# A change to a kernel

A Trainium2 kernel in Tile for eight cores. Each change is traced through the code before it is run; then its result is given, and at the end why.

## The inputs

From the reference program:

~~~python
D_MODEL = 1024
BATCH = 1
SEQ = 512
DEPTH = 2
CHUNK = 64
Q_BLOCK = 128
EPS = 1e-6
NEG_INF = -1e30
A_HEADS = 8
A_HEAD_DIM = 64
B_HEADS = 8
B_NOPE = 64
B_ROPE = 32
B_V = 64
B_Q_LORA = 384
B_KV_LORA = 256
ROPE_THETA = 10000.0
C_HEADS = 8
C_HEAD_DIM = 64
C_LEFT_CHUNKS = 8
C_BAND = (C_LEFT_CHUNKS + 1) * CHUNK
REL_CLIP = 256
N_BRANCH = 3
BRANCH_WIDTH = 512
D_FF = 4 * D_MODEL
A_W = A_HEADS * A_HEAD_DIM
C_W = C_HEADS * C_HEAD_DIM
B_QUP = B_HEADS * (B_NOPE + B_ROPE)
B_KVUP = B_HEADS * (B_NOPE + B_V)
IN_SIZES = (A_W, A_W, A_W, A_HEADS, B_Q_LORA, B_KV_LORA, B_ROPE, C_W, C_W, C_W, N_BRANCH * D_MODEL)
IN_WIDTH = sum(IN_SIZES)
kernel_name = "hybrid_fox_mla_chunkrel_gated_encoder"
_drawn_inputs = setup_float32
def setup_float32(seed: int = 0) -> dict:
    key = jax.random.key(0)
    ks = jax.random.split(key, 20)
    f32 = jnp.float32
    def nrm(k, shape, fan_in, gain=1.0):
        return jax.random.normal(k, shape, f32) * (gain * fan_in ** -0.5)
    def gain(k, shape):
        return 1.0 + 0.02 * jax.random.normal(k, shape, f32)
    res = (2 * DEPTH) ** -0.5
    return {
        "x": jax.random.normal(ks[0], (BATCH, SEQ, D_MODEL), f32),
        "norm_mix": gain(ks[1], (DEPTH, D_MODEL)),
        "w_in": nrm(ks[2], (DEPTH, D_MODEL, IN_WIDTH), D_MODEL),
        "b_forget": jax.random.uniform(ks[3], (DEPTH, A_HEADS), f32, 1.0, 4.0),
        "b_gate": 0.1 * jax.random.normal(ks[4], (DEPTH, N_BRANCH * D_MODEL), f32),
        "qk_norm_a": gain(ks[5], (DEPTH, 2, A_HEAD_DIM)),
        "mla_q_norm": gain(ks[6], (DEPTH, B_Q_LORA)),
        "mla_kv_norm": gain(ks[7], (DEPTH, B_KV_LORA)),
        "w_q_up": nrm(ks[8], (DEPTH, B_Q_LORA, B_QUP), B_Q_LORA),
        "w_kv_up": nrm(ks[9], (DEPTH, B_KV_LORA, B_KVUP), B_KV_LORA),
        "qk_norm_b_nope": gain(ks[10], (DEPTH, 2, B_NOPE)),
        "qk_norm_b_rope": gain(ks[11], (DEPTH, 2, B_ROPE)),
        "qk_norm_c": gain(ks[12], (DEPTH, 2, C_HEAD_DIM)),
        "rel_bias": 0.1 * jax.random.normal(ks[13], (DEPTH, C_HEADS, 2 * REL_CLIP + 1), f32),
        "w_branch": nrm(ks[14], (DEPTH, N_BRANCH, BRANCH_WIDTH, D_MODEL), BRANCH_WIDTH),
        "w_out": nrm(ks[15], (DEPTH, D_MODEL, D_MODEL), D_MODEL, res),
        "norm_ffn": gain(ks[16], (DEPTH, D_MODEL)),
        "w_ff1": nrm(ks[17], (DEPTH, D_MODEL, D_FF), D_MODEL),
        "w_ff2": nrm(ks[18], (DEPTH, D_FF, D_MODEL), D_FF, res),
    }
def setup_float32(seed=0):
    import zlib
    import numpy as np
    out = dict(_drawn_inputs(seed))
    spreads = {}
    factors = {'norm_mix': 8.0,
     'b_gate': 8.0,
     'qk_norm_a': 8.0,
     'mla_q_norm': 8.0,
     'mla_kv_norm': 8.0,
     'qk_norm_b_nope': 8.0,
     'qk_norm_b_rope': 8.0,
     'qk_norm_c': 8.0,
     'rel_bias': 8.0,
     'norm_ffn': 3.528}
    for name, (base, spread) in spreads.items():
        noise = np.random.default_rng([zlib.crc32(name.encode()), seed]).standard_normal(out[name].shape)
        drawn = base * np.exp(spread * noise) if base else spread * noise
        out[name] = __import__('jax').numpy.asarray(drawn.astype(out[name].dtype))
    for name, factor in factors.items():
        out[name] = (out[name] * factor).astype(out[name].dtype)
    return out
def setup_inputs():
    return {k: jnp.asarray(v).astype(jnp.bfloat16) for k, v in setup_float32(0).items()}
~~~

## The kernel

This version passes the check below. Parts that the changes do not touch are left out, as marked.

~~~python
import numpy as np
import ml_dtypes
from concourse import mybir, bass
BF = mybir.dt.bfloat16
F32 = mybir.dt.float32
H16 = mybir.dt.float16
F32R = mybir.dt.float32r
AF = mybir.ActivationFunctionType
OP = mybir.AluOpType
AX = mybir.AxisListType
ALL = ("core_a", "core_b", "hbm")
GROUPS = [list(range(8))]
EPS = 1e-6
ORDER = "S0 n3 q0 g0 M0 n0 n1 q1 X0 k0 n2 S1 D0 T0 a0 S2 E0 F0 M1 g1 M2 X1 D1 X2 S3 T1 M3 a1 V0 D2 X3 S4 F1 E1 S5 Y0 D3 T2 M5 V1 F2 E2 M4 V2 Y1 T3 X4 g2 Y2 E3 X5 D4 D5 T4 V3 E4 Y3 a2 T5 V4 E5 Y4 V5 Y5 w4 P0 P1"
NEG = -1e30
OFF_QA, OFF_KA, OFF_VA, OFF_FA = 0, 512, 1024, 1536
OFF_QC, OFF_KC, OFF_VC, OFF_GL = 2216, 2728, 3240, 3752
def input_shard_spec():
    return {
        "x": (None, ALL, None),
        "w_q_up": (None, None, ALL),
        "w_kv_up": (None, None, ALL),
        "rel_bias": (None, ALL, None),
        "w_ff1": (None, None, ALL),
        "w_ff2": (None, ALL, None),
    }
def _constants():
    i = np.arange(128)
    ident = np.eye(128, dtype=np.float32)
    ones = np.ones((128, 128), np.float32)
    blk64 = np.where((i[:, None] // 64) == (i[None, :] // 64), 1.0 / 64, 0.0)
    bq = np.zeros((128, 128))
    bq[:64, :64] = 1.0 / 64
    bq[64:96, 64:] = 1.0 / 32
    bk = np.zeros((128, 128))
    bk[:64, :64] = 1.0 / 64
    bkr = np.zeros((128, 128))
    bkr[:32, :] = 1.0 / 32
    flip = ident[::-1].copy()
    mcaus = np.where(i[:, None] <= i[None, :], 0.0, NEG)
    mchunk = np.where((i[:, None] // 64) <= (i[None, :] // 64), 0.0, NEG)
    tri = (i[:, None] <= i[None, :]).astype(np.float32)
    sel = (i[:, None] % 32 == i[None, :]).astype(np.float32)
    mats = np.stack([ident, ones, bkr, blk64, bq, bk, flip, mcaus, mchunk, sel], 1)
    inv = 10000.0 ** (-np.arange(16, dtype=np.float32) / 16)
    ang = np.arange(512, dtype=np.float32)[:, None] * inv[None, :].astype(np.float32)
    cos, sin = np.cos(ang).T, np.sin(ang).T
    tab = np.concatenate([cos, cos, -sin, sin], 0).astype(np.float32)
    return mats.reshape(128, -1).astype(ml_dtypes.bfloat16), tab
def kernel(tc, ins, outs):
    nc = tc.nc
# ... lines 52 to 54 left out
    bext = nc.dram_tensor("bext", [2, 768], BF)
    out = outs[0][0]
    with tc.sbuf_pool(name="cst", bufs=1) as cst, tc.sbuf_pool(name="w2", bufs=1) as w2, \
            tc.sbuf_pool(name="w1", bufs=1) as w1, tc.sbuf_pool(name="act", bufs=1) as act, \
            tc.sbuf_pool(name="wk", bufs=2) as wk, tc.sbuf_pool(name="wp", bufs=4) as wp, \
            tc.sbuf_pool(name="sm", bufs=4) as sm, \
            tc.psum_pool(name="pmm", bufs=1) as pmm, tc.psum_pool(name="psc", bufs=4) as psc, \
# ... lines 62 to 65 left out
        V, A, P, T = nc.vector, nc.scalar, nc.gpsimd, nc.tensor
# ... lines 67 to 69 left out
        def sync_dep(i, d, why):
            tc.add_manual_dep(i.ins, d.ins.name, mybir.DependencyInfo(mybir.DependencyClass.Sync, mybir.DependencyReason.DATA), reason=why)
        def wdma(out, in_):
            i = nc.sync.dma_start(out=out, in_=in_)
            for d in (gate[0], chain[-lim[0]] if len(chain) >= lim[0] else None):
                if d is not None:
                    sync_dep(i, d, "load order")
            chain.append(i)
        A.preload_act_table_set("natural_log_exp_and_others")
        POOLS = {"m": (pmm, "mm"), "s": (psc, "s"), "t": (pst, "t"), "y": (py, "y")}
        def ps(kind, shape=(128, 512)):
            pool, nm = POOLS[kind]
            return pool.tile(list(shape), F32, name=nm)
        def gather(dsts, srcs, **kw):
            with tc.collective(replica_groups=GROUPS, shared_outs=list(dsts), sems=len(dsts)) as cc:
                incs = [cc.remote_dma_broadcast_einops(d, s, remote_sem=m, **kw) for d, s, m in zip(dsts, srcs, cc.sems)]
                for d, n, m in zip(dsts, incs, cc.sems):
                    cc.wait_inc(m, n, acquire=[d])
        xin = act.tile([64, 1024], BF, name="xin")
        dma(out=xin[:], in_=ins["x"][0])
        md = mats_d[:].rearrange("p (a b) -> p a b", a=10)
        matsa = cst.tile([128, 2, 128], BF, name="matsa")
        dma(out=matsa[:], in_=md[:, 0:2, :])
        gm = cst.tile([16, 128], BF, name="gm")
        dma(out=gm[:], in_=ins["norm_mix"][:].rearrange("l (c p) -> (l c) p", p=128))
        ident, ones = matsa[:, 0, :], matsa[:, 1, :]
        mats = cst.tile([128, 7, 128], BF, name="mats")
        bkr, flip, mcaus, mchunk = mats[:, 0, :], mats[:, 4, :], mats[:, 5, :], mats[:, 6, :]
        gr = cst.tile([48, 128], BF, name="gr")
        grm_ = cst.tile([36, 128], BF, name="grm_")
        V.memset(grm_[:], 0.0)
        grb = cst.tile([6, 128], BF, name="grb")
        grf = cst.tile([16, 128], BF, name="grf")
        V.memset(gr[:], 0.0)
        bfg = cst.tile([128, 2], BF, name="bfg")
        selc = cst.tile([128, 1], BF, name="selc")
        rmr = cst.tile([128, 3, 128], F32R, name="rmr")
        blk64, bq, bk = [rmr[:, a, :] for a in range(3)]
        umat = cst.tile([128, 512], BF, name="umat")
        V.memset(umat[:], 1.0)
        V.memset(bfg[:], 0.0)
        tabo = cst.tile([64, 64], F32, name="tabo")
        tab = cst.tile([128, 512], F32, name="tab")
        gtab = cst.tile([128, 512], F32, name="gtab")
        V.memset(tab[0:64, :], 1.0)
        tts = [cst.tile([128, 512], BF, name=f"tt{l}") for l in range(2)]
        def load_gains(part):
            if part == 0:
                dma(out=gr[26:30, 0:64], in_=ins["qk_norm_a"][:].rearrange("l i d -> (l i) d"))
                dma(out=gr[26:30, 64:128], in_=ins["qk_norm_c"][:].rearrange("l i d -> (l i) d"))
            else:
                dma(out=grm_[0:6, :], in_=ins["mla_q_norm"][:].rearrange("l (c p) -> (l c) p", p=128))
                dma(out=grm_[6:10, :], in_=ins["mla_kv_norm"][:].rearrange("l (c p) -> (l c) p", p=128))
                dma(out=grm_[32:36, 0:64], in_=ins["qk_norm_b_nope"][:].rearrange("l i d -> (l i) d"))
                dma(out=grm_[32:36, 64:96], in_=ins["qk_norm_b_rope"][:].rearrange("l i d -> (l i) d"))
        def load_bg():
            dma(out=grf[:], in_=ins["norm_ffn"][:].rearrange("l (c p) -> (l c) p", p=128))
            for l in range(2):
                dma(out=grb[3 * l:3 * l + 3, :], in_=ins["b_gate"][l, bass.ds(pid * 384, 384)].rearrange("(j p) -> j p", p=128))
        def load_consts():
            dma(out=bext[:, 0:513], in_=ins["rel_bias"][:, 0, :])
            dma(out=bext[:, 513:768], in_=ins["rel_bias"][:, 0, 512:513].to_broadcast([2, 255]))
            dma(out=tab[64:128, :], in_=tab_d[:])
            for l in range(2):
                dma(out=tts[l][:], in_=bass.AP(bext[:].tensor, l * 768 + 129, [[1, 128], [1, 512]]))
        def load_lora(l, w, a=0, b=4):
            wi = ins["w_in"][l].rearrange("(k p) n -> p k n", p=128)
            if a == 0:
                w["lo"] = w2.tile([128, 8, 720], BF, name="wlo")
            for h in range(a, b):
                wdma(w["lo"][:, 2 * h:2 * h + 2, 0:680], wi[:, 2 * h:2 * h + 2, OFF_FA:OFF_FA + 680])
        def load_qkv(l, w, names):
            wi = ins["w_in"][l].rearrange("(k p) n -> p k n", p=128)
            offs = {"q": (OFF_QA, OFF_QC), "k": (OFF_KA, OFF_KC), "v": (OFF_VA, OFF_VC)}
            for nm in names:
                oa, oc = offs[nm]
                t = w2.tile([128, 8, 128], BF, name="w" + nm)
                wdma(t[:, :, 0:64], wi[:, :, bass.ds(pid * 64 + oa, 64)])
                wdma(t[:, :, 64:128], wi[:, :, bass.ds(pid * 64 + oc, 64)])
                w[nm] = t
        def load_up(l, w):
            wi = ins["w_in"][l].rearrange("(k p) n -> p k n", p=128)
            qu = ins["w_q_up"][l].rearrange("(k p) n -> p k n", p=128)
            w["qu"] = w2.tile([128, 3, 128], BF, name="wqu")
            wdma(w["qu"][:, :, 0:96], qu)
            wdma(w["qu"][:, :, 96:112], qu[:, :, 80:96])
            wdma(w["qu"][:, :, 112:128], qu[:, :, 64:80])
            w["kvu"] = w2.tile([128, 2, 128], BF, name="wkvu")
            wdma(w["kvu"][:], ins["w_kv_up"][l].rearrange("(k p) n -> p k n", p=128))
            w["g"] = w2.tile([128, 8, 384], BF, name="wg")
            for h in range(4):
                wdma(w["g"][:, 2 * h:2 * h + 2], wi[:, 2 * h:2 * h + 2, bass.ds(pid * 384 + OFF_GL, 384)])
        def load_mid(l, w):
            wb = ins["w_branch"][l]
            w["ac"] = w1.tile([128, 8, 1024], BF, name="wac")
# ... lines 165 to 167 left out
            w["b"] = w1.tile([128, 4, 1024], BF, name="wb")
# ... lines 169 to 172 left out
            w["o"] = w1.tile([128, 8, 1024], BF, name="wo")
# ... lines 174 to 176 left out
            w["f1"] = w2.tile([128, 8, 512], BF, name="wf1")
            f1 = ins["w_ff1"][l].rearrange("(k p) n -> p k n", p=128)
            w["f2"] = w2.tile([128, 4, 1024], BF, name="wf2")
# ... lines 180 to 184 left out
        W = [{}, None]
# ... lines 186 to 191 left out
        xT = act.tile([128, 8, 64], F32, name="xT")
# ... lines 193 to 195 left out
        G = cst.tile([128, 56], F32, name="G")
# ... lines 197 to 199 left out
        epst = cst.tile([128, 1], F32, name="epst")
        V.memset(epst[:], EPS)
        onest = cst.tile([128, 1], F32, name="onest")
        V.memset(onest[:], 1.0)
        gq = cst.tile([128, 4], F32, name="gq")
        hbg = cst.tile([128, 6], F32, name="hbg")
        nbf = cst.tile([128, 2], F32, name="nbf")
        onef = cst.tile([128, 128], F32R, name="onef")
        cumr = cst.tile([128, 512], F32R, name="cumr")
        def make_gains():
            gp = ps("t", (128, 4))
            T.matmul(gp[:], gr[0:30], ident[0:30, 26:30], start=True, stop=True)
            V.tensor_copy(G[:, 42:46], gp[:])
            for l in range(2):
                V.tensor_scalar_mul(gq[:, 2 * l:2 * l + 1], G[:, 42 + 2 * l:43 + 2 * l], 0.125)
        def make_gains_b():
            V.tensor_copy(grm_[32:36, 96:112], grm_[32:36, 80:96])
            V.tensor_copy(grm_[32:36, 112:128], grm_[32:36, 64:80])
            gp = ps("t", (128, 36))
            T.matmul(gp[:], grm_[:], ident[0:36, 0:36], start=True, stop=True)
            V.tensor_copy(G[:, 32:42], gp[:, 0:10])
            V.tensor_copy(G[:, 46:50], gp[:, 32:36])
            for l in range(2):
                V.tensor_scalar_mul(gq[:, 2 * l + 1:2 * l + 2], G[:, 46 + 2 * l:47 + 2 * l], float(96 ** -0.5))
        def make_bg():
            gp = ps("t", (128, 22))
            T.matmul(gp[:, 0:6], grb[:], ident[0:6, 0:6], start=True, stop=True)
            T.matmul(gp[:, 6:22], grf[:], ident[0:16, 0:16], start=True, stop=True)
            V.tensor_scalar_mul(hbg[:], gp[:, 0:6], 0.5)
            V.tensor_copy(G[:, 16:32], gp[:, 6:22])
        def warm(n):
            p = ps("t")
            for _ in range(n):
                T.matmul(p[:], ident, umat[:], start=True, stop=True)
        def rms_pow(dst, src, scale, p=-0.5):
            A.activation(dst, src, AF.Ln, bias=epst[0:src.shape[0], :], scale=scale)
            return A.activation(dst, dst, AF.Exp, scale=p)
        def split(p, gcol, rr, name, rows, eng=None):
            hi = act.tile([128, 512], H16, name=name + "h")
            lo = act.tile([128, 512], H16, name=name + "l")
            if gcol is not None:
                V.scalar_tensor_tensor(rr[0:rows], p[0:rows], gcol, rr[0:rows], OP.mult, OP.mult)
            V.tensor_copy(hi[0:rows], rr[0:rows])
            (eng or P).tensor_tensor(lo[0:rows], rr[0:rows], hi[0:rows], OP.subtract)
            return hi, lo
        HS = [slice(0, 4), slice(4, 8)]
        xsrc = [xp[:, 0:256].rearrange("p (c t) -> p c t", t=64), xp[:, 256:512].rearrange("p (c t) -> p c t", t=64)]
        PIECES = [(0, 4), (4, 6), (6, 8)]
        pieces = [(0, 4), (4, 8)]
        def rt(a):
            return a.rearrange("p (r t) -> p r t", t=64)
        for l in range(2):
            w = W[l]
            sq = wk.tile([128, 8, 64], BF, name="sqo")
            xg = wk.tile([128, 8, 64], F32, name="xgf", tag="fa")
# ... lines 255 to 261 left out
            r = act.tile([128, 64], F32, name="r")
            rms_pow(r[:], ss[:], 1.0 / 1024)
            warm(8 if l == 0 else 4)
            hown = wk.tile([128, 8, 64], H16, name="hown")
            hT = [act.tile([128, 8, 4, 64], H16, name=f"hT{h}") for h in range(2)]
# ... lines 267 to 283 left out
            grm = act.tile([128, 8, 64], F32, name="grm")
            irm = act.tile([128, 64], F32, name="irm")
            lown = act.tile([128, 5, 64], H16, name="lown")
            lT = act.tile([128, 8, 5, 64], H16, name="lT")
            l5own = act.tile([128, 64], H16, name="l5own")
            l5 = act.tile([128, 8, 64], H16, name="l5")
            P.memset(l5own[64:128, :], 0.0)
            def lora_mm():
                lo = w["lo"]
                V.tensor_copy(lo[:, :, 680:696], lo[:, :, 664:680])
                V.tensor_copy(lo[:, :, 696:712], lo[:, :, 648:664])
                V.tensor_copy(lo[:, :, 712:720], lo[:, :, 0:8])
                lp = bp["lp"] = ps("y")
                for c in (5, 0, 1, 2, 3, 4):
                    m = 128 if c < 5 else 72
                    for k in range(8):
                        T.matmul(lp[0:m, c * 64:c * 64 + 64], lo[:, k, 8 + c * 128:8 + c * 128 + m], hown[:, k, :], start=k == 0, stop=k == 7)
            def lora_post():
                lp = bp["lp"]
                gk = 47 + 2 * l
                lsq = wk.tile([128, 6, 64], BF, name="lsq")
                A.activation(lsq[0:32, 5, :], lp[0:32, 320:384], AF.Square)
                A.activation(lsq[:, 0:3, :], lp[:, 0:192].rearrange("p (c t) -> p c t", t=64), AF.Square, scale=384 ** -0.5)
                A.activation(lsq[:, 3:5, :], lp[:, 192:320].rearrange("p (c t) -> p c t", t=64), AF.Square, scale=1.0 / 16)
                fa = sm.tile([128, 64], F32, name="fa")[64:72]
                A.activation(fa, lp[64:72, 320:384], AF.Identity, scale=-1.0, bias=nbf[64:72, l:l + 1])
                lss = ps("t", (128, 192))
                T.matmul(lss[:, 128:192], bkr[0:32], lsq[0:32, 5, :], start=True, stop=True)
                for c in range(3):
                    T.matmul(lss[:, 0:64], ones, lsq[:, c, :], start=c == 0, stop=c == 2)
                for c in range(2):
                    T.matmul(lss[:, 64:128], ones, lsq[:, 3 + c, :], start=c == 0, stop=c == 1)
                lr = act.tile([128, 192], F32, name="lr")
                rms_pow(lr[:], lss[:], 1.0)
                gkr = sm.tile([64, 1], F32, name="gkr")
                V.tensor_copy(gkr[:], G[64:128, gk:gk + 1])
                k1 = sm.tile([32, 64], F32, name="kb_")
                k2 = sm.tile([32, 64], F32, name="kc_")
                V.scalar_tensor_tensor(k1[:], lp[0:32, 320:384], gkr[0:32], tabo[0:32], OP.mult, OP.mult)
                V.scalar_tensor_tensor(k2[:], lp[32:64, 320:384], gkr[32:64], tabo[32:64], OP.mult, OP.mult)
                lg = wk.tile([128, 5, 64], F32, name="lg", tag="fb")
                lp5 = lp[:, 0:320].rearrange("p (c t) -> p c t", t=64)
                V.tensor_tensor(lg[:, 0:3], lp5[:, 0:3], G[:, 32 + 3 * l:35 + 3 * l].unsqueeze(2).to_broadcast([128, 3, 64]), OP.mult)
                V.tensor_tensor(lg[:, 3:5], lp5[:, 3:5], G[:, 38 + 2 * l:40 + 2 * l].unsqueeze(2).to_broadcast([128, 2, 64]), OP.mult)
                V.tensor_tensor(k1[:], k1[:], k2[:], OP.add)
                ab = sm.tile([128, 64], F32, name="ab")[64:72]
                V.scalar_tensor_tensor(ab, fa, -1.0, fa, OP.mult, OP.min)
                A.activation(ab, ab, AF.Exp)
                A.activation(ab, ab, AF.Ln, bias=onest[64:72])
                nlf = sm.tile([128, 64], F32, name="nlf")[64:72]
                V.tensor_tensor(k1[:], k1[:], lr[0:32, 128:192], OP.mult)
                V.tensor_tensor(lown[:, 0:3], lg[:, 0:3], lr[:, 0:64].unsqueeze(1).to_broadcast([128, 3, 64]), OP.mult)
                V.tensor_copy(l5own[0:32, :], k1[:])
                V.scalar_tensor_tensor(nlf, fa, 0.0, ab, OP.max, OP.add)
                V.tensor_tensor(l5own[32:64, :], k1[:], l5own[0:32, :], OP.subtract)
                V.tensor_copy(l5own[64:72, :], nlf)
                lowni = V.tensor_tensor(lown[:, 3:5], lg[:, 3:5], lr[:, 64:128].unsqueeze(1).to_broadcast([128, 2, 64]), OP.mult)
                V.tensor_tensor(l5own[96:104, :], nlf, l5own[64:72, :], OP.subtract)
                with tc.collective(replica_groups=GROUPS, shared_outs=[l5[:], lT[:]], sems=2) as cc:
                    n5 = cc.remote_dma_broadcast_einops(l5[:], l5own[:], remote_sem=cc.sems[0], repeat="R p t -> S p R t")
                    nT = cc.remote_dma_broadcast_einops(lT[:], lown[:], remote_sem=cc.sems[1], repeat="R p c t -> S p R c t")
                    cc.wait_inc(cc.sems[0], n5, acquire=[l5[:]])
                    cc.wait_inc(cc.sems[1], nT, acquire=[lT[:]])
                gate[0] = lowni
                load_mid(l, w)
                gate[0] = None
                if l == 0:
                    W[1] = {}
                    load_lora(1, W[1])
                    load_qkv(1, W[1], "qkv")
                    load_up(1, W[1])
            def hk(k):
                return hT[k // 4][:, :, k % 4, :]
            def qk_mm(nm, p, a, b):
                for k in range(a, b):
                    T.matmul(rt(p[:]), w[nm][:, k, 0:128], hk(k), start=k == 0, stop=k == 7)
            def square(p, rows=128):
                sq = wk.tile([128, 512], F32R, name="sq")
                A.activation(sq[0:rows], p[0:rows], AF.Square)
                return sq
            def stat(sq, mat, rows=128):
                s = ps("t")
                T.matmul(s[:], mat[0:rows], sq[0:rows], start=True, stop=True)
                return s
            def norm(s, rows=128):
                rr = wk.tile([128, 512], F32, name="rr", tag="fa")
                rms_pow(rr[0:rows], s[0:rows], 1.0)
                return rr
            vac = act.tile([128, 4, 128], H16, name="vac")
            qac, kac = [], []
            def v_mm(a, b):
                if a == 0:
                    bp["V"] = ps("m")
                vp = bp["V"]
                for tb in range(a, b):
                    for k in range(8):
                        for o in range(2):
                            T.matmul(vp[64 * o:64 * o + 64, tb * 128:tb * 128 + 128], hT[k // 4][:, 2 * tb + o, k % 4, :], w["v"][:, k, :], start=k == 0, stop=k == 7)
            def cum_scan():
                cs = wk.tile([128, 512], F32, name="cs", tag="fb")[64:128]
                V.tensor_tensor_scan(cs, umat[64:128, :], l5[64:128].rearrange("p r t -> p (r t)"), 0.0, OP.mult, OP.add)
                A.copy(cumr[64:128], cs)
                bp["cs"] = cs
            def qkv():
                def q_part():
                    qp = bp["qp"] = ps("s")
                    qk_mm("q", qp, 0, 8)
                    bp["sq_q"] = square(qp)
                if l == 0:
                    make_gains_b()
                    q_part()
                lora_mm()
                lora_post()
                if l == 1:
                    grm_ops()
                if l == 1:
                    q_part()
                qp, sq_q = bp["qp"], bp["sq_q"]
                kp = ps("s")
                qk_mm("k", kp, 0, 4)
                if l == 0:
                    V.tensor_copy(rmr[:], mats[:, 1:4, :])
                st_q = stat(sq_q, blk64)
                if l == 0:
                    make_gains()
                    sf = sm.tile([128, 1], F32, name="sf")
                    V.tensor_copy(sf[:], selc[:])
                    V.tensor_scalar(onef[:], ident, 0.0, sf[:], OP.mult, OP.add)
                rr_q = norm(st_q)
                qk_mm("k", kp, 4, 8)
                sq_k = square(kp)
                v_mm(0, 2)
                st_k = stat(sq_k, blk64)
                qac.extend(split(qp, gq[:, 2 * l:2 * l + 1], rr_q, "qac", 128))
                P.tensor_tensor(gtab[:], tab[:], gq[:, 2 * l + 1:2 * l + 2].to_broadcast([128, 512]), OP.mult)
                rr_k = norm(st_k)
                v_mm(2, 4)
                if l == 0:
                    make_bg()
                    grm_ops()
                bup_mm_q()
                bup_mm_kv()
                bup_sq()
                if l == 0:
                    kac.extend(split(kp, G[:, 43 + 2 * l:44 + 2 * l], rr_k, "kac", 128, V))
                    cum_scan()
                else:
                    cum_scan()
                    kac.extend(split(kp, G[:, 43 + 2 * l:44 + 2 * l], rr_k, "kac", 128, V))
                V.tensor_tensor(cumr[0:64], bp["cs"], cumr[64:128], OP.subtract)
            vb = act.tile([128, 4, 64], H16, name="vb")
            qb, kb = [], []
            def lk(c, lo=0, hi=128):
                return lT[lo:hi, :, c, :]
            bp = {}
            def bup_mm_q():
                qp = bp["q"] = ps("s")
                for c in range(3):
                    T.matmul(rt(qp[:]), w["qu"][:, c, :], lk(c), start=c == 0, stop=c == 2)
            def bup_mm_kv():
                kp = bp["k"] = ps("s")
                for c in range(2):
                    T.matmul(rt(kp[0:64]), w["kvu"][:, c, 0:64], lk(3 + c), start=c == 0, stop=c == 1)
                vp = bp["v"] = ps("y")
                for b in range(4):
                    for c in range(2):
                        for o in range(2):
                            T.matmul(vp[64 * o:64 * o + 64, b * 64:b * 64 + 64], lT[:, 2 * b + o, 3 + c, :], w["kvu"][:, c, 64:128], start=c == 0, stop=c == 1)
            def bup_sq():
                bp["sq"] = square(bp["q"]), square(bp["k"], 64)
            def bup_n(i):
                if i == 0:
                    bp["rr_q"] = norm(stat(bp["sq"][0], bq))
                elif i == 1:
                    bp["rr_k"] = norm(stat(bp["sq"][1], bk, 64), 64)
                elif i == 2:
                    A.copy(vb[:], bp["v"][:, 0:256].rearrange("p (b n) -> p b n", n=64))
                    A.preload_act_table_set("exp_and_others")
                else:
                    V.tensor_copy(vac[:].rearrange("p b n -> p (b n)"), bp["V"][:])
            def bup_q(i):
                if i == 0:
                    bp["qg"] = wk.tile([128, 512], F32, name="qg", tag="fb")
                    V.tensor_tensor(bp["qg"][:], bp["q"][:], gtab[:], OP.mult)
                    return
                qg = bp["qg"]
                rr_q = bp["rr_q"]
                V.tensor_tensor(rr_q[:], qg[:], rr_q[:], OP.mult)
                qb.extend(split(None, None, rr_q, "qb", 128))
            def bup_k():
                rr_k = bp["rr_k"]
                for i in range(2):
                    kbt = act.tile([128, 512], H16, name="kb" + "hl"[i])
                    for j in range(2):
                        P.tensor_copy(rt(kbt[64 + 32 * j:96 + 32 * j, :]), l5[32 * i:32 * i + 32])
                    kb.append(kbt)
                V.scalar_tensor_tensor(rr_k[0:64], bp["k"][0:64], G[0:64, 47 + 2 * l:48 + 2 * l], rr_k[0:64], OP.mult, OP.mult)
                V.tensor_copy(kb[0][0:64], rr_k[0:64])
                P.tensor_tensor(kb[1][0:64], rr_k[0:64], kb[0][0:64], OP.subtract)
            gown = act.tile([128, 8, 3, 64], H16, name="gown")
            gall = act.tile([128, 24, 64], H16, name="gall")
            gps = {}
            def gate_mm(n, bank="m"):
                gps[n] = p = ps(bank)
                for k in range(8):
                    T.matmul(rt(p[:]), w["g"][:, k, n * 128:n * 128 + 128], hk(k), start=k == 0, stop=k == 7)
            def gate_act(n):
                A.activation(gown[:, :, n, :], rt(gps[n][:]), AF.Tanh, scale=0.5, bias=hbg[:, 3 * l + n:3 * l + n + 1])
                if n == 2:
                    gather([gall[:].rearrange("p (r j) t -> p r j t", j=3)], [gown[:]], rearrange="R p S j t -> S p R j t")
            tt = tts[l]
            SRC = {"A": (qac, kac, 0, 64), "C": (qac, kac, 64, 128), "B": (qb, kb, 0, 128)}
            units = [("CA", (3,)), ("CA", (2,)), ("CA", (1, 0)), ("B", (3,)), ("B", (1, 0)), ("B", (2,))]
            st = {}
            ys = {}
            yg = {}
            def blocks(u):
                off = 0
                for i in units[u][1]:
                    yield i, off, 128 * (i + 1)
                    off += 128 * (i + 1)
            def scores(u):
                kinds = units[u][0]
                ts = {kd: ps("s") for kd in kinds}
                last = len(units[u][1]) - 1
                for j, (a, b) in enumerate(((0, 0), (1, 0), (0, 1))):
                    for x, (i, o, n) in enumerate(blocks(u)):
                        for kd in kinds:
                            q, k, lo, hi = SRC[kd]
                            T.matmul(ts[kd][:, o:o + n], q[a][lo:hi, i * 128:i * 128 + 128], k[b][lo:hi, 0:n], start=j == 0 and x == 0, stop=j == 2 and kd != "A" and x == last)
                    if j == 0:
                        for i, o, n in blocks(u):
                            for kd in kinds:
                                s = ts[kd]
                                T.matmul(s[:, o + i * 128:o + n], mcaus if kd == "A" else mchunk, ident, start=False, stop=False)
                                if kd == "C":
                                    for b in range(i + 1):
                                        d = i - b
                                        T.matmul(s[:, o + b * 128:o + b * 128 + 128], tt[:, d * 128:d * 128 + 128], flip, start=False, stop=False)
                if "A" in kinds:
                    for x, (i, o, n) in enumerate(blocks(u)):
                        T.matmul(ts["A"][:, o:o + n], onef[:], cumr[:, 0:n], start=False, stop=x == last)
                for kd in kinds:
                    st[u, kd] = [ts[kd]]
            def rmax(u):
                for kd in units[u][0]:
                    nm = sm.tile([128, 2], F32, name="nm")
                    for x, (i, o, n) in enumerate(blocks(u)):
                        V.reduce_max(nm[:, x:x + 1], st[u, kd][0][:, o:o + n], AX.X, negate=True)
                    st[u, kd].append(nm)
            def expo(u):
                kinds, bl = units[u]
                nb = len(bl)
                for kd in kinds:
                    s, nm = st[u, kd]
                    p = wp.tile([128, 512], H16, name="p")
                    den = sm.tile([128, 2], F32, name="den")
                    for x, (i, o, n) in enumerate(blocks(u)):
                        A.activation(p[:, o:o + n], s[:, o:o + n], AF.Exp, bias=nm[:, x:x + 1], accum_out=den[:, x:x + 1])
                    st[u, kd] = [p, den]
            def diag(u):
                kinds, bl = units[u]
                nb = len(bl)
                for kd in kinds:
                    p, den = st[u, kd]
                    rc = sm.tile([128, 2], F32, name="rc")
                    V.reciprocal(rc[:, 0:nb], den[:, 0:nb])
                    dg = sm.tile([128, 2, 128], H16, name="dg")
                    for x in range(nb):
                        V.tensor_scalar_mul(dg[:, x, :], ident, rc[:, x:x + 1])
                    st[u, kd] = [p, dg]
            def transp(u):
                kinds = units[u][0]
                for kd in kinds:
                    p, dg = st[u, kd]
                    pt = ps("t")
                    for x, (i, o, n) in enumerate(blocks(u)):
                        for b in range(i + 1):
                            T.matmul(pt[:, o + b * 128:o + b * 128 + 128], p[:, o + b * 128:o + b * 128 + 128], dg[:, x, :], start=True, stop=True)
                    ptb = wp.tile([128, 512], H16, name="ptb")
                    st[u, kd] = [pt, ptb, o + n]
            def evac(u, kd):
                pt, ptb, w_ = st[u, kd]
                (A.copy if kd == "C" or (kd == "B" and u % 2 == 0) else V.tensor_copy)(ptb[:, 0:w_], pt[:, 0:w_])
            def pv(u):
                kinds, bl = units[u]
                if bl[0] == 3:
                    ys[kinds] = (ps("y"), act.tile([128, 512], H16, name="y" + kinds))
                yp, y = ys[kinds]
                for i, o, n in blocks(u):
                    for b in range(i + 1):
                        for kd in kinds:
                            ptb = st[u, kd][1]
                            v = vb[:, b, :] if kd == "B" else vac[:, b, SRC[kd][2]:SRC[kd][3]]
                            po_ = 64 if kd == "C" else 0
                            T.matmul(yp[po_:po_ + 64, i * 128:i * 128 + 128], v, ptb[:, o + b * 128:o + b * 128 + 128], start=b == 0, stop=b == i)
            def yout(u):
                kinds, bl = units[u]
                yp, y = ys[kinds]
                rows = 128 if kinds == "CA" else 64
                c0, c1 = bl[-1] * 128, bl[0] * 128 + 128
                V.tensor_copy(y[0:rows, c0:c1], yp[0:rows, c0:c1])
                if u in (2, 5):
                    ysrc = y[0:rows].rearrange("p (s t) -> p s t", t=64)
                    if kinds == "CA":
                        g = act.tile([128, 8, 64], H16, name="ygCA")
                        gather([g[:]], [ysrc], rearrange="R p S t -> S p R t")
                    else:
                        g = act.tile([128, 12, 64], H16, name="ygB")
                        parts = [g[0:64, 4:12], g[64:128, 0:8]]
                        with tc.collective(replica_groups=GROUPS, shared_outs=parts, sems=1) as cc:
                            inc = 0
                            for d in parts:
                                inc += cc.remote_dma_broadcast_einops(d, ysrc, remote_sem=cc.sems[0], rearrange="R p S t -> S p R t")
                            cc.wait_inc(cc.sems[0], inc, acquire=parts)
                    yg[kinds] = g
            def ct(a):
                return a.rearrange("p (c t) -> p c t", t=64)
            mg = wk.tile([128, 8, 64], H16, name="mg", tag="mg")
            mt = wk.tile([128, 8, 64], H16, name="mt", tag="mg")
            pca = {}
            def proj_ca(h):
                if h == 0:
                    pca["C"], pca["A"] = ps("m"), ps("s")
                for dc in range(4 * h, 4 * h + 4):
                    for j in range(8):
                        for p, o in ((pca["A"], 0), (pca["C"], 64)):
                            T.matmul(p[:, dc * 64:dc * 64 + 64], w["ac"][o:o + 64, j, dc * 128:dc * 128 + 128], yg["CA"][o:o + 64, j, :], start=j == 0, stop=j == 7)
            def merge_ca():
                for h in range(2):
                    for kd, d, g0 in (("C", mg, 16), ("A", mt, 0)):
                        V.scalar_tensor_tensor(d[:, HS[h]], gall[:, g0 + 4 * h:g0 + 4 * h + 4, :], 1.0, ct(pca[kd][:])[:, HS[h]], OP.add, OP.mult)
                    V.tensor_tensor(mg[:, HS[h]], mg[:, HS[h]], mt[:, HS[h]], OP.add)
            def grm_ops():
                P.tensor_tensor(grm[:], G[:, 16 + 8 * l:24 + 8 * l].unsqueeze(2).to_broadcast([128, 8, 64]), r[:].unsqueeze(1).to_broadcast([128, 8, 64]), OP.mult)
                P.tensor_tensor(irm[:], r[:], r[:], OP.mult)
            OPS = {"S": scores, "M": rmax, "X": expo, "D": diag, "T": transp, "V": pv, "Y": yout, "g": gate_mm, "a": gate_act, "P": proj_ca,
                   "E": lambda u: evac(u, units[u][0][-1]), "F": lambda u: evac(u, "C"), "w": warm,
                   "q": bup_q, "k": lambda u: bup_k(), "n": bup_n}
            qkv()
            for o in ORDER.split():
                OPS[o[0]](int(o[1]))
            merge_ca()
            mgb = act.tile([128, 8, 64], H16, name="mgb")
            for h in range(2):
                pb = ps("s")
                for dc in range(4 * h, 4 * h + 4):
                    for j in range(4):
                        T.matmul(pb[:, (dc % 4) * 64:(dc % 4) * 64 + 64], w["b"][:, j, dc * 128:dc * 128 + 128], yg["B"][:, 4 + j, :], start=j == 0, stop=j == 3)
                t0 = wk.tile([128, 4, 64], H16, name="mt2", tag="mt2")
                V.scalar_tensor_tensor(t0[:], gall[:, 8 + 4 * h:12 + 4 * h, :], 1.0, ct(pb[:, 0:256]), OP.add, OP.mult)
                V.tensor_tensor(mgb[:, HS[h]], mg[:, HS[h]], t0[:], OP.add)
            x1 = act.tile([128, 8, 64], F32, name="x1")
            fown = wk.tile([128, 8, 64], H16, name="fown")
            ops = [ps("y"), ps("s")]
            for h in range(2):
                for kh in range(2):
                    for dc in range(4):
                        for k in range(4 * kh, 4 * kh + 4):
                            T.matmul(ops[h][:, dc * 64:dc * 64 + 64], w["o"][:, k, (4 * h + dc) * 128:(4 * h + dc) * 128 + 128], mgb[:, k, :], start=k == 0 and dc == 0, stop=k == 7 and dc == 3)
                V.scalar_tensor_tensor(x1[:, HS[h]], ct(ops[h][:, 0:256]), 0.5, xT[:, HS[h]], OP.mult, OP.add)
                V.tensor_tensor(fown[:, HS[h]], x1[:, HS[h]], grm[:, HS[h]], OP.mult)
            fT = [act.tile([128, 8, 4, 64], H16, name=f"fT{h}", tag=f"fT{h}") for h in range(2)]
            gather([fT[h][:] for h in range(2)], [fown[:, HS[h]] for h in range(2)], repeat="R p c t -> S p R c t")
            sq = wk.tile([128, 8, 64], BF, name="sqo")
            A.activation(sq[:], x1[:], AF.Square)
            ss = ps("s", (128, 64))
            for c in range(8):
                T.matmul(ss[:], ones, sq[:, c, :], start=c == 0, stop=c == 7)
            warm(6)
            r2 = act.tile([128, 64], F32, name="r2")
            V.tensor_scalar(r2[:], ss[:], 1.0 / 1024, EPS, OP.mult, OP.add)
            V.tensor_tensor(r2[:], r2[:], irm[:], OP.mult)
            V.reciprocal(r2[:], r2[:])
            V.tensor_scalar_mul(r2[:], r2[:], 256.0)
            hid = act.tile([128, 4, 512], H16, name="hid")
            fps = [ps("m"), ps("y"), ps("t"), ps("t")]
            for h in range(2):
                for m in range(4):
                    for k in range(4):
                        kk = 4 * h + k
                        T.matmul(rt(fps[m][:]), w["f1"][:, kk, m * 128:m * 128 + 128], fT[h][:, :, k, :], start=kk == 0, stop=kk == 7)
            for m in range(4):
                rl = wk.tile([128, 512], F32, name="rl", tag="fb")
                V.tensor_scalar_max(rl[:], fps[m][:], 0.0)
                A.activation(hid[:, m, :], rl[:], AF.Square, scale=0.0625)
            A.preload_act_table_set("natural_log_exp_and_others")
            po = [act.tile([128, 8, b - a, 64], H16, name=f"po{x}") for x, (a, b) in enumerate(PIECES)]
            def put(dc, src):
                for x, (a, b) in enumerate(PIECES):
                    if a <= dc < b:
                        if dc % 2:
                            V.tensor_copy(po[x][:, :, dc - a, :], rt(src[:]))
                        else:
                            A.copy(po[x][:, :, dc - a, :], rt(src[:]))
            f2p = [ps("s") for _ in range(4)]
            for m in range(4):
                for c in range(4):
                    T.matmul(f2p[c][:], w["f2"][:, m, c * 128:c * 128 + 128], hid[:, m, :], start=m == 0, stop=m == 3)
            for c in range(4):
                put(c, f2p[c])
            for c in range(4):
                p = ps("mytt"[c])
                for m in range(4):
                    T.matmul(p[:], w["f2"][:, m, (4 + c) * 128:(4 + c) * 128 + 128], hid[:, m, :], start=m == 0, stop=m == 3)
                put(4 + c, p)
            fr = [act.tile([128, 8, b - a, 64], H16, name=f"fr{x}", tag=("fT0", "fT1", "fr2")[x]) for x, (a, b) in enumerate(PIECES)]
            gather([f[:] for f in fr], [p[:] for p in po], rearrange="R p S c t -> S p R c t")
            xn = act.tile([128, 8, 64], F32 if l == 0 else BF, name="xT" if l == 0 else "xb")
            ots = []
            for x, (a, b) in enumerate(PIECES):
                n = (b - a) * 64
                p = ps("s")
                for rk in range(8):
                    T.matmul(p[:, 0:n], ident, fr[x][:, rk].rearrange("p c t -> p (c t)"), start=rk == 0, stop=rk == 7)
                if l == 0:
                    warm(3)
                t0 = wk.tile([128, 4, 64], F32, name="ft")
                V.tensor_tensor(t0[:, 0:b - a], ct(p[:, 0:n]), r2[:].unsqueeze(1).to_broadcast([128, b - a, 64]), OP.mult)
                V.tensor_tensor(xn[:, a:b], t0[:, 0:b - a], x1[:, a:b], OP.add)
                if l == 1:
                    ot = act.tile([64, 2 * n], BF, name=f"ot{x}")
                    p = ps("t", (64, 512))
                    for c in range(a, b):
                        T.matmul(p[:, (c - a) * 128:(c - a) * 128 + 128], xn[:, c, :], ident, start=True, stop=True)
                    V.tensor_copy(ot[:], p[:, 0:2 * n])
                    ots.append(ot)
            xT = xn
            pieces = PIECES
            xsrc = [xT[:, a:b] for a, b in PIECES]
        ogs = [(w2, act, act)[x].tile([64, 8, 128 * (b - a)], BF, name=f"og{x}", tag=("wlo", "hT0", "hT1")[x]) for x, (a, b) in enumerate(PIECES)]
        gather([o[:] for o in ogs], [o[:] for o in ots], repeat="R p f -> S p R f")
        for x, (a, b) in enumerate(PIECES):
            dma(out=out.rearrange("(r p) f -> p r f", p=64)[:, :, a * 128:b * 128], in_=ogs[x][:])
~~~

## The check

Each version is built for the chip and then run in the instruction-level simulator with its race detector on. The run must end, and the outputs must be finite and agree with the reference within bounds. A version can fail by a data race, a semaphore race, a deadlock, NaN or inf, wrong values, a read of memory that it has not written, or a refusal by the build. The simulator fills memory that was never written with NaN and refuses most reads of bytes that still belong to an earlier tile. Tile gives a tile its slot at its first write; tiles of one tag take their slots in the order in which the code first writes them, while other ready work may be reordered; a deadlock over slots is found when the kernel is built. The race detector takes semaphore waits and drains, with what follows from them, as order. Queue order serves between TensorE's matmuls and transposes, except in the row-tile case below; on another engine it does not order a compute instruction's write after an earlier compute instruction's read, whatever the distance. It also counts as data races, when nothing orders them, two engines on one PSUM bank and 32-partition quadrant, reads included; two matmuls from different row tiles of one tiling mode into one bank and quadrant; and two Pool instructions in which different Q7 cores both read or both write the same 16 partitions, the cores being counted from each operand's start partition. A wait on an engine's compute instruction covers its earlier compute instructions. Most reads of SBUF or PSUM bytes last written under another tensor's name are refused, padding included.

## Change 1, to the kernel above

~~~diff
--- before.py
+++ after.py
@@ -11,7 +11,7 @@
 ALL = ("core_a", "core_b", "hbm")
 GROUPS = [list(range(8))]
 EPS = 1e-6
-ORDER = "S0 n3 q0 g0 M0 n0 n1 q1 X0 k0 n2 S1 D0 T0 a0 S2 E0 F0 M1 g1 M2 X1 D1 X2 S3 T1 M3 a1 V0 D2 X3 S4 F1 E1 S5 Y0 D3 T2 M5 V1 F2 E2 M4 V2 Y1 T3 X4 g2 Y2 E3 X5 D4 D5 T4 V3 E4 Y3 a2 T5 V4 E5 Y4 V5 Y5 w4 P0 P1"
+ORDER = "S0 q0 n0 n3 b0 g0 M0 n1 X0 k0 q1 n2 S1 D0 a0 T0 M1 S2 F0 E0 X1 g1 M2 D1 X2 V0 S3 a1 D2 T1 S4 F1 E1 M3 T2 Y0 V1 F2 E2 X3 M4 V2 S5 D3 X4 Y1 T3 Y2 g2 D4 M5 E3 X5 T4 D5 V3 E4 Y3 a2 T5 V4 E5 Y4 V5 Y5 P0 P1 w3"
 NEG = -1e30
 OFF_QA, OFF_KA, OFF_VA, OFF_FA = 0, 512, 1024, 1536
 OFF_QC, OFF_KC, OFF_VC, OFF_GL = 2216, 2728, 3240, 3752
@@ -393,6 +393,8 @@
                     make_gains_b()
                     q_part()
                 lora_mm()
+                if l == 0:
+                    V.tensor_copy(rmr[:], mats[:, 1:4, :])
                 lora_post()
                 if l == 1:
                     grm_ops()
@@ -401,8 +403,6 @@
                 qp, sq_q = bp["qp"], bp["sq_q"]
                 kp = ps("s")
                 qk_mm("k", kp, 0, 4)
-                if l == 0:
-                    V.tensor_copy(rmr[:], mats[:, 1:4, :])
                 st_q = stat(sq_q, blk64)
                 if l == 0:
                     make_gains()
@@ -416,21 +416,14 @@
                 st_k = stat(sq_k, blk64)
                 qac.extend(split(qp, gq[:, 2 * l:2 * l + 1], rr_q, "qac", 128))
                 P.tensor_tensor(gtab[:], tab[:], gq[:, 2 * l + 1:2 * l + 2].to_broadcast([128, 512]), OP.mult)
+                cum_scan()
+                V.tensor_tensor(cumr[0:64], bp["cs"], cumr[64:128], OP.subtract)
                 rr_k = norm(st_k)
                 v_mm(2, 4)
-                if l == 0:
-                    make_bg()
-                    grm_ops()
                 bup_mm_q()
                 bup_mm_kv()
                 bup_sq()
-                if l == 0:
-                    kac.extend(split(kp, G[:, 43 + 2 * l:44 + 2 * l], rr_k, "kac", 128, V))
-                    cum_scan()
-                else:
-                    cum_scan()
-                    kac.extend(split(kp, G[:, 43 + 2 * l:44 + 2 * l], rr_k, "kac", 128, V))
-                V.tensor_tensor(cumr[0:64], bp["cs"], cumr[64:128], OP.subtract)
+                kac.extend(split(kp, G[:, 43 + 2 * l:44 + 2 * l], rr_k, "kac", 128, V))
             vb = act.tile([128, 4, 64], H16, name="vb")
             qb, kb = [], []
             def lk(c, lo=0, hi=128):
@@ -453,14 +446,18 @@
                 bp["sq"] = square(bp["q"]), square(bp["k"], 64)
             def bup_n(i):
                 if i == 0:
-                    bp["rr_q"] = norm(stat(bp["sq"][0], bq))
+                    bp["rr_q"] = norm(bp["st"][0])
                 elif i == 1:
-                    bp["rr_k"] = norm(stat(bp["sq"][1], bk, 64), 64)
+                    bp["rr_k"] = norm(bp["st"][1], 64)
                 elif i == 2:
                     A.copy(vb[:], bp["v"][:, 0:256].rearrange("p (b n) -> p b n", n=64))
                     A.preload_act_table_set("exp_and_others")
                 else:
                     V.tensor_copy(vac[:].rearrange("p b n -> p (b n)"), bp["V"][:])
+            def bias(i):
+                if l == 0:
+                    make_bg()
+                    grm_ops()
             def bup_q(i):
                 if i == 0:
                     bp["qg"] = wk.tile([128, 512], F32, name="qg", tag="fb")
@@ -520,6 +517,8 @@
                                     for b in range(i + 1):
                                         d = i - b
                                         T.matmul(s[:, o + b * 128:o + b * 128 + 128], tt[:, d * 128:d * 128 + 128], flip, start=False, stop=False)
+                if u == 0:
+                    bp["st"] = stat(bp["sq"][0], bq), stat(bp["sq"][1], bk, 64)
                 if "A" in kinds:
                     for x, (i, o, n) in enumerate(blocks(u)):
                         T.matmul(ts["A"][:, o:o + n], onef[:], cumr[:, 0:n], start=False, stop=x == last)
@@ -619,7 +618,7 @@
                 P.tensor_tensor(irm[:], r[:], r[:], OP.mult)
             OPS = {"S": scores, "M": rmax, "X": expo, "D": diag, "T": transp, "V": pv, "Y": yout, "g": gate_mm, "a": gate_act, "P": proj_ca,
                    "E": lambda u: evac(u, units[u][0][-1]), "F": lambda u: evac(u, "C"), "w": warm,
-                   "q": bup_q, "k": lambda u: bup_k(), "n": bup_n}
+                   "q": bup_q, "k": lambda u: bup_k(), "n": bup_n, "b": bias}
             qkv()
             for o in ORDER.split():
                 OPS[o[0]](int(o[1]))
@@ -650,12 +649,22 @@
             ss = ps("s", (128, 64))
             for c in range(8):
                 T.matmul(ss[:], ones, sq[:, c, :], start=c == 0, stop=c == 7)
-            warm(6)
+            warm(3)
             r2 = act.tile([128, 64], F32, name="r2")
             V.tensor_scalar(r2[:], ss[:], 1.0 / 1024, EPS, OP.mult, OP.add)
             V.tensor_tensor(r2[:], r2[:], irm[:], OP.mult)
             V.reciprocal(r2[:], r2[:])
             V.tensor_scalar_mul(r2[:], r2[:], 256.0)
+            if l == 1:
+                xhl = w2.tile([128, 2, 8, 64], BF, name="xhl", tag="wq")
+                xr = wk.tile([128, 8, 64], F32, name="xr", tag="fa")
+                P.tensor_copy(xhl[:, 0], x1[:])
+                P.tensor_tensor(xr[:], x1[:], xhl[:, 0], OP.subtract)
+                P.tensor_copy(xhl[:, 1], xr[:])
+                rtp = ps("s", (64, 1))
+                T.matmul(rtp[:], r2[0:1, :], onest[0:1, :], start=True, stop=True)
+                r2t = act.tile([64, 1], F32, name="r2t")
+                V.tensor_copy(r2t[:], rtp[:])
             hid = act.tile([128, 4, 512], H16, name="hid")
             fps = [ps("m"), ps("y"), ps("t"), ps("t")]
             for h in range(2):
@@ -667,7 +676,10 @@
                 rl = wk.tile([128, 512], F32, name="rl", tag="fb")
                 V.tensor_scalar_max(rl[:], fps[m][:], 0.0)
                 A.activation(hid[:, m, :], rl[:], AF.Square, scale=0.0625)
-            A.preload_act_table_set("natural_log_exp_and_others")
+            if l == 0:
+                A.preload_act_table_set("natural_log_exp_and_others")
+            else:
+                xtok = w2.tile([64, 1024], F32, name="xtok", tag="wg")
             po = [act.tile([128, 8, b - a, 64], H16, name=f"po{x}") for x, (a, b) in enumerate(PIECES)]
             def put(dc, src):
                 for x, (a, b) in enumerate(PIECES):
@@ -683,34 +695,43 @@
             for c in range(4):
                 put(c, f2p[c])
             for c in range(4):
+                if l == 1 and c == 2:
+                    for hh in range(2):
+                        p = ps("s", (64, 512))
+                        for cc in range(4):
+                            for q in range(2):
+                                T.matmul(p[:, cc * 128:cc * 128 + 128], xhl[:, q, 4 * hh + cc, :], ident, start=q == 0, stop=q == 1)
+                        A.copy(xtok[:, 512 * hh:512 * hh + 512], p[:])
                 p = ps("mytt"[c])
                 for m in range(4):
                     T.matmul(p[:], w["f2"][:, m, (4 + c) * 128:(4 + c) * 128 + 128], hid[:, m, :], start=m == 0, stop=m == 3)
                 put(4 + c, p)
             fr = [act.tile([128, 8, b - a, 64], H16, name=f"fr{x}", tag=("fT0", "fT1", "fr2")[x]) for x, (a, b) in enumerate(PIECES)]
             gather([f[:] for f in fr], [p[:] for p in po], rearrange="R p S c t -> S p R c t")
-            xn = act.tile([128, 8, 64], F32 if l == 0 else BF, name="xT" if l == 0 else "xb")
-            ots = []
+            if l == 1:
+                break
+            xn = act.tile([128, 8, 64], F32, name="xT")
             for x, (a, b) in enumerate(PIECES):
                 n = (b - a) * 64
                 p = ps("s")
                 for rk in range(8):
                     T.matmul(p[:, 0:n], ident, fr[x][:, rk].rearrange("p c t -> p (c t)"), start=rk == 0, stop=rk == 7)
-                if l == 0:
-                    warm(3)
+                warm(3)
                 t0 = wk.tile([128, 4, 64], F32, name="ft")
                 V.tensor_tensor(t0[:, 0:b - a], ct(p[:, 0:n]), r2[:].unsqueeze(1).to_broadcast([128, b - a, 64]), OP.mult)
                 V.tensor_tensor(xn[:, a:b], t0[:, 0:b - a], x1[:, a:b], OP.add)
-                if l == 1:
-                    ot = act.tile([64, 2 * n], BF, name=f"ot{x}")
-                    p = ps("t", (64, 512))
-                    for c in range(a, b):
-                        T.matmul(p[:, (c - a) * 128:(c - a) * 128 + 128], xn[:, c, :], ident, start=True, stop=True)
-                    V.tensor_copy(ot[:], p[:, 0:2 * n])
-                    ots.append(ot)
             xT = xn
             pieces = PIECES
             xsrc = [xT[:, a:b] for a, b in PIECES]
+        ots = []
+        for x, (a, b) in enumerate(PIECES):
+            p = ps("s", (64, 512))
+            for c in range(b - a):
+                for rk in range(8):
+                    T.matmul(p[:, c * 128:c * 128 + 128], fr[x][:, rk, c, :], ident, start=rk == 0, stop=rk == 7)
+            ot = act.tile([64, 128 * (b - a)], BF, name=f"ot{x}")
+            V.scalar_tensor_tensor(ot[:], p[:, 0:128 * (b - a)], r2t[:], xtok[:, 128 * a:128 * b], OP.mult, OP.add)
+            ots.append(ot)
         ogs = [(w2, act, act)[x].tile([64, 8, 128 * (b - a)], BF, name=f"og{x}", tag=("wlo", "hT0", "hT1")[x]) for x, (a, b) in enumerate(PIECES)]
         gather([o[:] for o in ogs], [o[:] for o in ots], repeat="R p f -> S p R f")
         for x, (a, b) in enumerate(PIECES):
~~~

### Trace

1. Hunks in order.
   - `ORDER`: reordered, gains `b0`, and `w4` becomes a trailing `w3`. It touches, among others, tags s, t, m, y, p, ptb, nm, den, dg.
   - `qkv`: the `rmr` copy moves ahead of `lora_post`. `cum_scan` and the `cumr[0:64]` subtraction move ahead of `norm(st_k)`. `make_bg`/`grm_ops` leave `qkv`.
   - `bup_n`: reads `bp["st"]`. `bias` runs `make_bg` and `grm_ops` for l=0.
   - `scores`: at u=0 both stats are made, taking two t tiles.
   - FFN, l=1: new `xhl` (tag wq), `xr` (tag fa), `rtp` (tag s), `r2t` and `xtok` (tag wg). The last preload is dropped.
   - c==2: transposes of `xhl` into `xtok`. `break` after the gather.
   - Tail: per-piece sum and transpose in s, then `ot`.

2. How many banks are there per tag? `psc` has 4 and `pmm` 1; the lines for `pst` and `py` are left out. `fps = [ps("m"), ps("y"), ps("t"), ps("t")]` keeps two t tiles live together, and a partition has 8 banks, so t=2 and y=1.

3. Can t deadlock around S0? The l=0 writes run: gp (`make_gains`), st_k, stat q, stat k, gp (`make_bg`), pt of T0 (two tiles). The stats wait for the `make_gains` copy and for `norm(st_k)`, both earlier. gp of b0 needs stat q read by n0, and `S0 q0 n0 n3 b0` has it first. T0 needs gp read by `V.tensor_copy(G[:, 16:32]...)` and stat k read by n1, both earlier. For l=1 gp is absent, and T0 needs n0 and n1. Later: T1 needs F0 and E0, T2 needs F1 and E1, T3 F2, T4 E2, T5 E3. In the string all of these come first. No cycle forms.

4. Tag s, by count: qp, kp, bup q, bup k, S0 (two), S1 (two), S2 (two), S3, S4, S5, pca A. S0 needs the qac and kac splits, which are in `qkv`. S1 needs bup q (read by its square and q0) and bup k (its square and k0), and `k0 q1 n2 S1` satisfies that. S2 needs X0; S3 and S4 need X1; S5 needs X2; P0 needs X2 for its slot. `X1 g1 M2 D1 X2 V0 S3 ... S4 ... S5` agrees.

5. Tags m and y. V is freed by n3 before g0; then a0 before g1, a1 before g2, a2 before P0. y: lp freed in `lora_post`, bup v by n2 before V0, and the CA tile by Y2 before V3. These hold.

6. SBUF rings of four. p: X2 needs T0, X3 and X4 need T1, X5 needs T2. ptb: T2 needs V0, T3 and T4 V1, T5 V2. nm: M2 needs X0, M3 and M4 X1, M5 X2. den: X2 needs D0, X3 and X4 D1, X5 D2. dg: D2 needs T0, D3 and D4 T1, D5 T2. The order `... D0 a0 T0 ... D1 X2 V0 S3 a1 D2 T1 ... T2 Y0 V1 ... X3 M4 V2 S5 D3 X4 ...` meets every one. Per unit, S M X D T E V Y stay in sequence: unit 5 reads S5, M5, X5, D5, T5, E5, V5, Y5.

7. Tags fa and fb have two slots. n0 and n1 replace the rr tiles of qac and kac, both consumed in `qkv`. q1 and k0 are their readers. cs follows lg and precedes qg, and cs is consumed by `A.copy` and the subtraction. `cumr` complete before S0: both halves are written in `qkv`.

8. Does anything read before `make_bg`? `hbg` is read by `gate_act`, first at a0, after b0. G[:,16:24] is read by `grm_ops` directly after `make_bg`; `grm` and `irm` are read only after merging. G[:,24:32] for l=1 was written in l=0. `gq`, `nbf` and G[:,32:50] do not come from `make_bg`. The moved `rmr` copy reads `mats`; `lora_post`, next, reads `bkr` from the same tile and no load lies between. The load of `mats` itself is in lines left out.

9. Accumulation with the stats inside S0: they go to t banks, other than `ts["A"]` and `ts["C"]`, so no start flag clears an open group. The k stat uses rows 0:64 while C scores use rows 64:128, again in another bank. `bp["sq"]` exists by then through `bup_sq`.

10. Pool order: k0 now precedes q1. The copies `kbt[64 + 32 * j...]` from `l5` and the full-height `lo` of qb name different tiles, with no bytes shared. Does the Q7 rule, read as any shared 16 partitions, bite? The copies and the qb subtraction split cores differently, and whether the scheduler puts a wait between such a pair is not printed. The pair also stood in the other order before, so nothing in this text makes it newly exposed, but it stays a residual risk. The new Pool ops on `xhl` and `xr` all start at partition 0 on 128 partitions, with the same cores throughout, and their dependences are visible through tiles.

11. `xhl`: 2·8·64·2 = 2048 B, and wq is 8·128·2 = 2048 B; equal. The last wq reader is `qk_mm("q")` of l=1. `xtok`: 4096 B inside wg's 6144 B, whose last reader is g2. `xr` is 2048 B, as rr. `xb` is gone (1024 B) and `r2t` is 4 B; space shrinks.

12. `rtp`: lhsT `r2[0:1, :]` [1,64] and rhs `onest[0:1, :]` [1,1], both F32, giving [64,1] with entry t = r2[0,t]. Are rows of r2 equal? `ss` comes from an all-ones stationary, and `irm` from `r`, computed from `ss` in left-out code at the layer start but used as a token scale replicated over partitions. An F32 matmul loads its own weights, so the operand is legal. PSUM receives fp32.

13. `xtok`: p[t, cc·128+d] = hi + lo of x1[d, 4hh+cc, t], with start at q=0 and stop at q=1, each column group finished before the next start. hh=0 fills 0:512 and hh=1 fills 512:1024, on 64 partitions: every byte read later is written. The two s tiles wait for f2p[0] and f2p[1], whose `put` calls come earlier. hi+lo in bf16 keeps about 16 bits, ample for a bf16 output.

14. Tail: x=0 has c=0..3, 512 columns; x=1 and x=2 have 256. lhsT `fr[x][:, rk, c, :]` is [128,64], and eight rk accumulate. `scalar_tensor_tensor` reads one PSUM tensor, `r2t` [64,1], and `xtok[:, 128a:128b]`, all starting at partition 0. Result r2·sum + x1 is the old formula, in token layout; `ogs` widths match 128(b−a). `break` skips only `xT`, `pieces` and `xsrc`, none used after. `x1`, `r2t`, `xtok` and `fr` are those of l=1. Loop names `cc` and `q` are rebound only in the outer function; the nested functions bind their own.

15. Dropping the last preload: afterwards ScalarE only copies, and the Trainium skill's ScalarE page says copy is filler in every table set. Warm tiles are never read, and their successors in t come from TensorE with operands from partition 0, in queue order.

16. Weighing: no cycle, no unwritten read, no illegal operand and no index slip was found. The riskiest new accesses are the t slot taken by b0 between the reads of the two stats, closed by `n0` ahead of `b0`, and `xtok` in wg, closed by its two full-half copies. What remains is the unprinted code and the Pool pair of step 10. The forecast is a pass.

Verdict before the run: it passes the check (chance of passing: 85 in 100).

### Result

The version passed the check.

## Why change 1 passed

A near version deadlocked:

~~~text
concourse.bass_interp.DeadlockException: Deadlock detected!
Tile ptb_808 (needed by I-823, InstTensorCopy from kernel.py::566) is waiting for a slot of tag 'ptb' (without tag= or offset=, a tile's tag is its name) of pool 'wp' (bufs=4); all of that tag's slots are held by ptb_720, ptb_726, ptb_779, ptb_784.
Tile t_829 (needed by I-830, InstMatmult from kernel.py::561) is waiting for a slot of tag 't' (without tag= or offset=, a tile's tag is its name) of pool 'pst' (bufs=2); all of that tag's slots are held by t_804, t_809.
[cut]
~~~

From that version to this one (the hunks that bear on the fault; 6 others are left out):

~~~diff
--- before.py
+++ after.py
@@ -12,5 +12,5 @@
 GROUPS = [list(range(8))]
 EPS = 1e-6
-ORDER = "S0 q0 n0 n3 b0 g0 M0 n1 X0 k0 n2 S1 D0 q1 a0 S2 M1 X1 T0 M2 g1 F0 E0 X2 D1 S3 D2 T1 S4 F1 M3 E1 X3 M4 T2 D3 S5 F2 E2 X4 T3 V0 E3 a1 V1 Y0 D4 V2 M5 T4 Y1 g2 E4 Y2 X5 D5 T5 a2 V3 E5 V4 Y3 V5 Y4 w4 Y5 P0 P1"
+ORDER = "S0 q0 n0 n3 b0 g0 M0 n1 X0 k0 q1 n2 S1 D0 a0 T0 M1 S2 F0 E0 X1 g1 M2 D1 X2 V0 S3 a1 D2 T1 S4 F1 E1 M3 T2 Y0 V1 F2 E2 X3 M4 V2 S5 D3 X4 Y1 T3 Y2 g2 D4 M5 E3 X5 T4 D5 V3 E4 Y3 a2 T5 V4 E5 Y4 V5 Y5 P0 P1 w3"
 NEG = -1e30
 OFF_QA, OFF_KA, OFF_VA, OFF_FA = 0, 512, 1024, 1536
~~~

The easiest place to break is the ring of four `ptb` slots against two `t` slots. A `ptb` tile takes its slot at its first write, the copy in `evac` (`F` or `E`), and gives it back once `pv` (`V`) has read it. Units 0 and 1 fill all four slots, so `F2` and `E2` need `V0` first. `T3` needs a `t` slot, which `F2` frees by reading the bank.

The near `ORDER` has `T2 D3 S5 F2 E2 X4 T3 V0`. Counting the matmuls between the printed ids fits `ptb_720`, `ptb_726` to unit 0, `ptb_779`, `ptb_784` to unit 1, `ptb_808` to unit 2's "C" and `t_829` to unit 3. `I-823` then waits for `V0`, `I-830` waits for `t_804` or `t_809`, and `V0` stands behind `T3` in the code. That the builder kept `V0` behind `T3` is likely; the message is cut.

The passing `ORDER` has `X2 V0 S3`, so unit 0's slots are free long before `F2 E2`; `V1` precedes `E3` and `E4`, and `V2` precedes `E5`. The rule, slots at first write and in code order per tag, comes from the check's text; the message confirms both pool sizes.

On a chip. No chip run of this version is shown, and a pass in the simulator leaves that open.

The trace in hindsight. The forecast was right. Step 6 decided it, together with step 3: they checked the `ptb` ring and the `t` ring that lock each other in the near version. One statement in step 6 is false: "ptb: T2 needs V0, T3 and T4 V1, T5 V2". `transp` only names the `ptb` tile and its matmuls write `t`; the slot is taken in `evac`, so it is F2 and E2 that need V0, E3 and E4 that need V1, and E5 that needs V2. The printed order meets these too. Step 14's "`break` skips only `xT`, `pieces` and `xsrc`" is also false: for l=1 it skips the `xn` tile and the whole summing loop with its `warm(3)` as well, which does no harm because the tail after the loop does that sum. Step 2 inferred `t`=2 from `fps` and the bank count, since the pool line is left out; the message prints bufs=2. Step 12 leaned on left-out code for `r`, and step 10 left the Pool pair open; the pass settles both for the simulator only.

To carry over. When an issue order such as `ORDER` is rearranged, find the instruction that first writes each ring tile, and check that the reader freeing its slot stands earlier than anything which waits on that write through a second ring.
